# A change to a kernel

A Trainium2 kernel in raw Bass. Each change is traced through the code before it is run; then its result is given, and at the end why.

## The inputs

From the reference program:

~~~python
D_MODEL = 1024
BATCH = 1
SEQ = 512
DEPTH = 2
DEC_BATCH = 8
DEC_SEQ = 16
PAST_LEN = 128
CHUNK = 64
N_A = DEPTH // 2
N_B = DEPTH - N_A
GLA_HEADS = 4
GLA_DK = D_MODEL // 2 // GLA_HEADS
GLA_DV = D_MODEL // GLA_HEADS
GLA_RANK = 16
GLA_TAU = 16.0
GLA_BLOCK = 16
QK_W = GLA_HEADS * GLA_DK
V_W = GLA_HEADS * GLA_DV
GLA_IN = 2 * QK_W + 2 * V_W + GLA_RANK
ATT_HEADS = 16
ATT_KV_HEADS = 2
ATT_GROUP = ATT_HEADS // ATT_KV_HEADS
HEAD_DIM = D_MODEL // ATT_HEADS
KV_W = ATT_KV_HEADS * HEAD_DIM
WINDOW = 128
D_FF = 2816
CONV_W = 3
EPS = 1e-6
kernel_name = 'yoco_gla_swa_sink_convffn_stream_step'
_drawn_inputs = setup_inputs
def setup_inputs(seed: int = 0) -> dict:
    key = jax.random.key(seed)
    ks = jax.random.split(key, 32)
    f32 = jnp.float32
    def nrm(k, shape, scale=1.0):
        return jax.random.normal(k, shape, f32) * scale
    win_rows = min(WINDOW, PAST_LEN)
    return {
        'x_prompt': nrm(ks[0], (BATCH, SEQ, D_MODEL)),
        'x_sample': nrm(ks[1], (DEC_BATCH, DEC_SEQ, D_MODEL)),
        'state_gla': nrm(ks[2], (N_A, DEC_BATCH, GLA_HEADS, GLA_DK, GLA_DV)),
        'cache_k': nrm(ks[3], (DEC_BATCH, win_rows, ATT_KV_HEADS, HEAD_DIM)),
        'cache_v': nrm(ks[4], (DEC_BATCH, win_rows, ATT_KV_HEADS, HEAD_DIM)),
        'state_ffn_conv': nrm(ks[5], (DEPTH, DEC_BATCH, CONV_W - 1, 2 * D_FF)),
        'norm_mix': 1.0 + nrm(ks[6], (DEPTH, D_MODEL), 0.05),
        'norm_ffn': 1.0 + nrm(ks[7], (DEPTH, D_MODEL), 0.05),
        'norm_kv': 1.0 + nrm(ks[8], (D_MODEL,), 0.05),
        'norm_final': 1.0 + nrm(ks[9], (D_MODEL,), 0.05),
        'gla_w_in': nrm(ks[10], (N_A, D_MODEL, GLA_IN), D_MODEL ** -0.5),
        'gla_w_g2': nrm(ks[11], (N_A, GLA_RANK, QK_W), GLA_RANK ** -0.5),
        'gla_b_g2': nrm(ks[12], (N_A, QK_W), 0.1),
        'gla_g_onorm': 1.0 + nrm(ks[13], (N_A, GLA_DV), 0.05),
        'gla_w_out': nrm(ks[14], (N_A, V_W, D_MODEL), V_W ** -0.5),
        'w_kv': nrm(ks[15], (D_MODEL, 2 * KV_W), D_MODEL ** -0.5),
        'att_w_q': nrm(ks[16], (N_B, D_MODEL, ATT_HEADS * HEAD_DIM), D_MODEL ** -0.5),
        'att_sinks': nrm(ks[17], (N_B, ATT_HEADS), 1.0),
        'att_w_o': nrm(ks[18], (N_B, ATT_HEADS * HEAD_DIM, D_MODEL), (ATT_HEADS * HEAD_DIM) ** -0.5),
        'ffn_w_up': nrm(ks[19], (DEPTH, D_MODEL, 2 * D_FF), D_MODEL ** -0.5),
        'ffn_conv_w': nrm(ks[20], (DEPTH, CONV_W, 2 * D_FF), CONV_W ** -0.5),
        'ffn_conv_b': nrm(ks[21], (DEPTH, 2 * D_FF), 0.02),
        'ffn_w_down': nrm(ks[22], (DEPTH, D_FF, D_MODEL), D_FF ** -0.5),
    }
def setup_inputs(seed=0):
    import zlib
    import numpy as np
    out = dict(_drawn_inputs(seed))
    spreads = {}
    factors = {'att_sinks': 8.0, 'ffn_conv_b': 2.986}
    for name, (base, spread) in spreads.items():
        noise = np.random.default_rng([zlib.crc32(name.encode()), seed]).standard_normal(out[name].shape)
        drawn = base * np.exp(spread * noise) if base else spread * noise
        out[name] = __import__('jax').numpy.asarray(drawn.astype(out[name].dtype))
    for name, factor in factors.items():
        out[name] = (out[name] * factor).astype(out[name].dtype)
    return out
~~~

## The kernel

This version passes the check below. Parts that the changes do not touch are left out, as marked.

~~~python
from contextlib import ExitStack
import concourse.bass as bass
from concourse import mybir
ALU = mybir.AluOpType
ACT = mybir.ActivationFunctionType
AX = mybir.AxisListType
F32 = mybir.dt.float32
F32R = mybir.dt.float32r
BF16 = mybir.dt.bfloat16
D = 1024
SEQ = 512
NS, SL = 8, 16
T = SEQ + NS * SL
KT = D // 128
TT = T // 128
HALF = T // 2
# ... lines 17 to 21 left out
NIT = FT // 2
CW = SEQ + 2 + NS * (SL + 2)
CC = CW - 2
NH, HD, KVH, WIN, CH = 16, 64, 2, 128, 64
EPS = 1e-6
def build(nc, A, O):
    ctx = ExitStack()
    with ctx:
        top = [16512]
        def at(name, shape, dt, offset):
            return nc.alloc_sbuf_tensor_at(name, shape, dt, offset=offset)
# ... lines 33 to 43 left out
            top[0] += (n + 31) // 32 * 32
            return o
        def sem(name):
# ... lines 47 to 52 stand in the diff
        DRAW_AREA = top[0]
        DRAW = sb("d_raw", [128, 2, D])
        WH = sb("w_hi", [128, 4, KT, 128], F32R)
        WL = sb("w_lo", [128, 4, KT, 128], F32R)
        d_area = area(4 * 4 * D)
        DH = at("d_hi", [128, 2, D], F32R, d_area)
        DL = at("d_lo", [128, 2, D], F32R, d_area + 8 * D)
        e_area = area(12 * KT * T)
        ident = sb("ident", [128, 128])
        ones = sb("ones", [128, 128])
        RB = sb("rstd_cols", [128, T])
        RT = sb("rstd_rows", [128, TT])
# ... lines 65 to 77 left out
        SSH = sb("head_sq", [128, 20])
# ... lines 79 to 129 left out
        YHF = [at(f"gated_hi_last{j}", [128, T], F32R, fo[0] - size([128, 4, CC], F32) + 4 * CC * j) for j in range(2)]
        YLF = [at(f"gated_lo_last{j}", [128, T], F32R, fo[0] - size([128, 4, CC], F32) + 4 * CC * (2 + j)) for j in range(2)]
        Y = fb("gated", [128, 2, T])
        YH = fb("gated_hi", [128, 2, T], F32R)
        YL = fb("gated_lo", [128, 2, T], F32R)
        TLC = fb("tail_cols", [128, NIT, 4, 18])
# ... lines 136 to 153 left out
        NFB = at("norm_final_rows", [128, D], F32, xs_area + 4 * KT * T)
        FSQ = at("final_squares", [128, D], F32, e_area + 12 * KT * T - 8 * T)
        YO = at("y_rows", [128, TT, D], F32, xs_area)
        PS = ctx.enter_context(nc.psum_tensor("ps", [128, 8, 512], F32))
# ... lines 158 to 164 left out
        full = sem("full")
        free = sem("free")
# ... lines 167 to 170 left out
        dlo = sem("dlo")
# ... lines 172 to 175 left out
        rt_sq = sem("rt_sq")
        rstd = sem("rstd")
# ... lines 178 to 218 left out
        yl = sem("yl")
        st_c = sem("st_c")
        tl_g = sem("tl_g")
        s_str = sem("s_str")
        s_tout = sem("s_tout")
        ysq = sem("ysq")
# ... lines 225 to 232 left out
        s_cache = sem("s_cache")
        s_vs = sem("s_vs")
# ... lines 235 to 240 stand in the diff
        a_sc = sem("a_sc")
        a_chain = sem("a_chain")
# ... lines 243 to 252 left out
        T_GL, T_KQ, T_VR, T_WO = 0, 2, 10, 26
        T_F = [34, 96]
# ... lines 255 to 266 left out
        FFN_UNITS = 6 + 12 * (NIT - 1) + 2 + KT
        U_KV = U_WO + KT + FFN_UNITS
# ... lines 269 to 275 stand in the diff
        RC = [0, 2, 3, 5, 6]
        STATS_READ = [0, U_GL + 2, U_F[0] + 3, U_Q + 1]
        GO = [TT - 1] + list(range(TT - 1))
# ... lines 279 to 290 left out
        def unit(u, n=HALF):
# ... lines 292 to 296 left out
        def round_tile(act, n0, i=0, inc=1):
            p0 = n0 // 2
            act.wait_ge(s_raw[p0 % 2], 16 * (p0 // 2 + 1) + 16 * i)
            half = (n0 % 2) * 128
            act.activation(WH[:, n0 % 4, :, :], WRAW[:, p0 % 2, :, half:half + 128],
                           ACT.Copy).then_inc(hi_done, inc)
        def rest_tile(v, n0, i=0, inc=1):
            p0 = n0 // 2
            half = (n0 % 2) * 128
# ... lines 306 to 321 stand in the diff
                    mm.then_inc(x_free, 1)
            mm.then_inc(full, 1)
        def fm_half(pe, n0, u0, f):
            for k in range(KT):
                for a, (w, x) in enumerate(((WH, XH), (WH, XL), (WL, XH))):
                    mm = pe.matmul(PS[:, 2 * (u0 % 4) + f, 0:HALF], w[:, n0 % 4, k, :],
                                   x[:, k, f * HALF:(f + 1) * HALF],
                                   start=(k == 0 and a == 0), stop=(k == KT - 1 and a == 2))
            return mm
        def tm_unit(pe, n0, u0, groups, i=0, fresh=None, release=False):
            pe.wait_ge(lo_done, n0 + 2 + 4 * i)
            pe.wait_ge(free, u0 - 3 + 8 * i)
            for f, t in enumerate(groups):
                for k in range(KT):
                    if fresh is not None:
                        pe.wait_ge(xl_done, fresh + k + 1)
                    for a, (x, w) in enumerate(((XH, WH), (XH, WL), (XL, WH))):
                        mm = pe.matmul(PS[:, 2 * (u0 % 4) + f, 0:256], x[:, k, 128 * t:128 * t + 128],
                                       w[:, n0 % 4:n0 % 4 + 2, k, :],
                                       start=(k == 0 and a == 0), stop=(k == KT - 1 and a == 2))
                    if release and k < KT - 1:
                        mm.then_inc(x_free, 1)
            mm.then_inc(full, 2 if release else 1)
        def stat_cols(pe, u, norm):
            pe.wait_ge(ss_done, (KT + 1) * norm)
            pe.wait_ge(free, u - 3)
            for f in range(2):
                mm = pe.matmul(PS[:, 2 * (u % 4) + f, 0:HALF], ones[:, :], SS[:, f * HALF:(f + 1) * HALF],
# ... lines 350 to 357 left out
        def root_cols(act, u):
            act.wait_ge(full, u + 1)
            act.activation(halves(RB[:, :]), unit(u), ACT.Sqrt, bias=eps[:, 0:1], scale=1.0 / D).then_inc(rt_sq, 1)
# ... lines 361 to 363 left out
        SSF = sb("final_sums", [128, TT])
# ... lines 365 to 368 left out
        def invert(v, count):
            v.wait_ge(rt_sq, count + 1)
            v.reciprocal(RB[:, :], RB[:, :]).then_inc(rstd, 1)
        def round_x(act, k, vec):
            act.activation(XH[:, k, :], X[:, k, :], ACT.Copy, scale=NW[:, vec + k:vec + k + 1]).then_inc(xh_done, 1)
        def rest_x(v, k, vec, base):
            v.wait_ge(xh_done, base + k + 1)
            v.scalar_tensor_tensor(out=XL[:, k, :], in0=X[:, k, :], scalar=NW[:, vec + k:vec + k + 1],
                                   in1=f32(XH[:, k, :]), op0=ALU.mult, op1=ALU.subtract).then_inc(xl_done, 1)
        def square_x(act, k, norm, k2=None, i=0):
# ... lines 379 to 381 left out
            x = X[:, k, :] if k2 is None else X[:, bass.ds(k2, 1), :].rearrange("p a t -> p (a t)")
            act.activation(SQ[:, k % 2, :], x, ACT.Square).then_inc(sq_done, 1)
        def add_and_resplit(v, n0, u0, vec, base):
            for j in range(KT - 1):
                add_x(v, j, u0 + j)
                rest_tile(v, n0 + 4 + j)
            for k in range(KT - 1):
                rest_x(v, k, vec, base)
            add_x(v, KT - 1, u0 + KT - 1)
            rest_x(v, KT - 1, vec, base)
            rest_tile(v, n0 + 4 + KT - 1)
        def square_and_resplit(act, n0, u0, norm, vec):
            for j in range(KT - 1):
                act.wait_ge(full, u0 + j + 1)
                round_tile(act, n0 + 4 + j)
                act.wait_ge(free, u0 + j + 1)
                square_x(act, j, norm)
            for k in range(KT - 1):
                act.wait_ge(x_free, 2 * (KT - 1) * (n0 // T_AO) + k + 1)
# ... lines 401 to 404 left out
            round_tile(act, n0 + 4 + KT - 1)
# ... lines 406 to 408 left out
        def add_squares(pool, k, norm, i=0):
            n = (KT + 1) * (norm - 1) + k
            pool.wait_ge(sq_done, KT * (norm - 1) + k + 1 + 4 * i)
            pool.wait_ge(ss_done, n + 1 + 4 * i)
            pool.tensor_tensor(SS[:, :], SS[:, :], SQ[:, k % 2, :], ALU.add).then_inc(ss_done, 1)
# ... lines 414 to 431 stand in the diff
                for m, u in enumerate(us):
                    w = u0 + base + u
                    if m == 0:
                        pe.wait_ge(yl, 2 * (NIT * L + i0) + 2 + 2 * i)
                    pe.wait_ge(dlo, 4 * (NIT * L + i0) + m // 2 + 1 + 4 * i)
                    pe.wait_ge(free, w - 3 + 12 * i)
                    for k in range(2):
                        for a, (wt, y) in enumerate(((DH, YH), (DH, YL), (DL, YH))):
# ... lines 440 to 445 stand in the diff
                n = NIT * (L + 1)
                for ms, k in ((range(4), 0), (range(4), 1), (range(4, 8), None)):
                    for m in ms:
                        w = u0 + base + m
                        pe.wait_ge(yl, 2 * n - (1 if k == 0 else 0))
                        if k != 1:
                            pe.wait_ge(dlo, 4 * (n - 1) + m // 2 + 1)
                            pe.wait_ge(free, w - 3)
                        for kk in ([k] if k is not None else [0, 1]):
                            for a, (wt, y) in enumerate(((DH, YHF), (DH, YLF), (DL, YHF))):
                                for f in range(2):
                                    mm = pe.matmul(PS[:, 2 * (w % 4) + f, 0:HALF], wt[:, kk, 128 * m:128 * m + 128],
                                                   y[kk][:, f * HALF:(f + 1) * HALF],
# ... lines 459 to 473 stand in the diff
            pe.wait_ge(free, u0 - 3)
            for n in range(NIT):
                b = 2 * (u0 % 4) + n // 8
                pe.transpose(PS[:, b, 64 * (n % 8):64 * (n % 8) + 64], STR[:, n, :], ident[0:64, 0:64])
            for c in range(4):
                o = 64 * (NIT - 8) + 2 * FT * c
                mm = pe.transpose(PS[:, b, o:o + 2 * FT], CRAW[:, c, :], ident[0:2 * FT, 0:2 * FT])
            mm.then_inc(full, 1)
            step(0, 0, True)
# ... lines 483 to 497 stand in the diff
                w = u0 + u
                if first and j == 0:
                    invert(v, RC[NORM_F[L]])
                    v.wait_ge(rstd, RC[NORM_F[L]] + 1)
# ... lines 502 to 514 stand in the diff
                v.tensor_tensor(UB[:, j, SEQ + 2:CW].rearrange("p (s c) -> p s c", s=NS)[:, :, 2:2 + SL],
                                PS[:, b + 1, nb:HALF].rearrange("p (s c) -> p s c", s=NS),
                                RB[:, SEQ:T].rearrange("p (s c) -> p s c", s=NS), ALU.mult).then_inc(free, inc)
            def tile_col(j, i0, i):
                return (FT if j >= 2 else 0) + j % 2 + 2 * i0 + 2 * i
            def conv_taps(j, i0, i):
# ... lines 521 to 523 left out
                v.scalar_tensor_tensor(out=CB[:, j, :], in0=UB[:, j, 1:1 + CC], scalar=CWT[:, 1, bass.ds(c, 1)],
                                       in1=CB[:, j, :], op0=ALU.mult, op1=ALU.add).then_inc(conv, 1)
                v.wait_ge(conv, 2 * n + 1 + 8 * i)
                v.scalar_tensor_tensor(out=CB[:, j, :], in0=UB[:, j, 2:2 + CC], scalar=CWT[:, 2, bass.ds(c, 1)],
                                       in1=CB[:, j, :], op0=ALU.mult, op1=ALU.add).then_inc(conv, 1)
            def gate(j, i0, i):
# ... lines 530 to 532 left out
                v.tensor_tensor(Y[:, j, 0:SEQ], CB[:, j, 0:SEQ], CB[:, 2 + j, 0:SEQ], ALU.mult)
                a = CB[:, j, SEQ:CC].rearrange("p (s c) -> p s c", s=NS)[:, :, 2:2 + SL]
                b = CB[:, 2 + j, SEQ:CC].rearrange("p (s c) -> p s c", s=NS)[:, :, 2:2 + SL]
                v.tensor_tensor(Y[:, j, SEQ:T].rearrange("p (s c) -> p s c", s=NS), a, b, ALU.mult).then_inc(y_done, 1)
            def rest_y(j, i0, i):
                n = 2 * (NIT * L + i0) + j
                v.wait_ge(yh, n + 1 + 2 * i)
                hi, lo = (YHF[j], YLF[j]) if i0 == NIT - 1 else (YH[:, j, :], YL[:, j, :])
                v.tensor_tensor(lo[:, :] if i0 == NIT - 1 else lo, Y[:, j, :], f32(hi[:, :] if i0 == NIT - 1 else hi),
                                ALU.subtract).then_inc(yl, 1)
            def rest_down(c, i0, i):
                v.wait_ge(dhi, 4 * (NIT * L + i0) + c + 1 + 4 * i)
# ... lines 545 to 558 stand in the diff
                    evac(j, b + u, i, i0, False)
                    if ahead:
                        rest_tile(v, t0 + 4 * i0 + j + 4, i)
                    conv_taps(j, i0, i)
# ... lines 563 to 577 stand in the diff
            def first_step():
# ... lines 579 to 587 stand in the diff
            v.memset(UB[:, :, 0:2], 0.0)
            v.wait_ge(full, u0 + 1)
# ... lines 590 to 594 left out
            v.wait_ge(st_c, L + 1)
            first_step()
# ... lines 597 to 622 stand in the diff
                act.wait_ge(conv, 8 * (NIT * L + i0) + 2 * j + 2 + 8 * i)
                act.activation(CB[:, j, :], CB[:, j, :], ACT.Silu).then_inc(silu, 1)
            def round_y(j, i0, i):
                act.wait_ge(y_done, 2 * (NIT * L + i0) + j + 1 + 2 * i)
                hi = YHF[j][:, :] if i0 == NIT - 1 else YH[:, j, :]
                act.activation(hi, Y[:, j, :], ACT.Copy).then_inc(yh, 1)
            def round_down(c, i0, i):
                act.activation(DH[:, :, 256 * c:256 * c + 256], DRAW[:, :, 256 * c:256 * c + 256],
# ... lines 631 to 642 stand in the diff
                        if j == 3 and not final:
                            round_y(0, i0, i)
                        tile_ahead(j, u0 + b + u)
                        tap0(j, i0, i, u0 + b + u)
                for j, u in zip((0, 1), gu):
                    w = u0 + b + u
                    if first and j == 0:
                        roots(act, u0 + 2)
                    tile_ahead(j, w)
                    if j == 1:
# ... lines 653 to 658 stand in the diff
                    round_y(1, i0, i)
# ... lines 660 to 667 stand in the diff
                    round_y(1, i0, i)
            step(0, 0, True)
# ... lines 670 to 676 stand in the diff
            for m in range(8 if nextnorm is not None else 0):
                square_x(act, m, nextnorm)
# ... lines 679 to 685 stand in the diff
                                   ones[:, 0:4].rearrange("p (a r) -> p a r", a=2), ALU.mult)
                pool.tensor_tensor(to[:, :, 2:18].rearrange("p a (s r) -> p a s r", s=NS),
                                   UB[:, a, SEQ + 2:CW].rearrange("p a (s c) -> p a s c", s=NS)[:, :, :, SL:SL + 2],
# ... lines 689 to 696 stand in the diff
            with pool.Fori(0, NIT - 2) as i:
                step(1, i)
# ... lines 699 to 705 left out
        def tail_stores(sp, L):
            sp.wait_ge(free, U_F[L] + FFN_UNITS)
            for j in range(4):
                tail_store(sp, L, j)
        def tail_store(sp, L, j):
            for o, r in ((O["conv_p"][L, 0], slice(18 * j, 18 * j + 2)),
                         (O["conv_s"][L].rearrange("s r c -> (s r) c"), slice(18 * j + 2, 18 * j + 18))):
                sp.dma_start(o.rearrange("r (h n two c) -> r h n two c", h=2, two=2, c=128)[:, j // 2, :, j % 2, :],
                             TLR[r, :, :]).then_inc(s_tout, 16)
        def ffn_sp(sp, L):
            t0 = T_F[L]
            def step(i0, i):
                for q in range(2):
                    p0 = t0 // 2 + 2 * i0 + q
# ... lines 720 to 724 left out
                if n:
                    sp.wait_ge(dlo, 4 * n + 4 * i)
# ... lines 727 to 780 left out
        def att_pe(pe):
# ... lines 782 to 905 left out
            for n in range(1, NATT + 3):
                if n < NATT:
                    scores(n)
                if n == NATT + 1:
                    pe.wait_ge(lo_done, T_AO + 1)
                    pe.wait_ge(a_ex, NATT - 1)
                    pe.wait_ge(a_ol, 2 * HALF // CH)
# ... lines 913 to 959 left out
        def att_dve(v):
            v.wait_ge(rt_sq, RC[2] + 1)
            v.reciprocal(RT[:, :], RT[:, :]).then_inc(rstd, 1)
            v.wait_ge(rstd, RC[2] + 1)
            for j, groups in enumerate(TMU):
                u = U_KV + j
                v.wait_ge(full, u + 1)
                if j == 1:
                    v.wait_ge(rt_sq, RC[2] + 2)
# ... lines 969 to 987 left out
            v.tensor_tensor(SKT[:, :], SKB[:, :], HB[:, :], ALU.mult).then_inc(sink_v, 1)
# ... lines 989 to 991 left out
            def maxima(n):
# ... lines 993 to 1004 left out
                v.tensor_reduce(m, sc, AX.X, ALU.max, negate=True).then_inc(a_chain, 1)
# ... lines 1006 to 1009 left out
            def normalise(n):
                b = n % 2
                v.wait_ge(a_ex, n + 1)
                v.tensor_tensor(ES[:, b, :], ES[:, b, :], SE[:, b, :], ALU.add).then_inc(a_sum, 1)
                v.wait_ge(a_sum, 2 * n + 1)
                v.reciprocal(ES[:, b, :], ES[:, b, :]).then_inc(a_sum, 1)
# ... lines 1016 to 1018 left out
                v.tensor_tensor(p, p, ES[:, b, :].rearrange("p (j k) -> p j k", k=1).to_broadcast([128, 4, w]), ALU.mult)                    .then_inc(a_p, 1)
# ... lines 1020 to 1031 left out
            v.reciprocal(RB[:, :], RB[:, :]).then_inc(rstd, 1)
            v.wait_ge(rstd, RC[2] + 2)
            for j in range(KT):
# ... lines 1035 to 1050 left out
                v.scalar_tensor_tensor(out=QF[:, j // 2, :, j % 2, :].rearrange("p (a c) q -> p a c q", a=2),
                                       in0=unit(u_q(j)).rearrange("p a (c q) -> p a c q", q=CH),
                                       scalar=HD ** -0.5, in1=RB[:, :].rearrange("p (a c q) -> p a c q", a=2, q=CH),
                                       op0=ALU.mult, op1=ALU.mult).then_inc(free, 1)
# ... lines 1055 to 1069 left out
        def att_act(act):
            load_table(act, ACT.Sqrt)
            act.wait_ge(s_stat, 1)
            act.activation(RT[:, :], PS[:, STAT_ROWS, 0:TT], ACT.Sqrt, bias=eps[:, 0:1], scale=1.0 / D).then_inc(rt_sq, 1)
# ... lines 1074 to 1077 left out
            mm.then_inc(rt_sq, 1)
# ... lines 1079 to 1090 left out
            def exponentials(n):
# ... lines 1092 to 1096 left out
                for j in range(4):
                    c, y = (j % 2, j // 2) if n < NPR else (j // 2, j % 2)
                    act.activation(probs(n, w * j, w), PS[:, score_bank(n) + c, w * y:w * y + w], ACT.Exp,
                                   bias=NM[:, b, j:j + 1], accum_out=ES[:, b, j:j + 1])
                act.activation(SE[:, b, :], SE[:, b, :], ACT.Exp).then_inc(a_ex, 1)
            def to_sbuf(n):
# ... lines 1103 to 1106 left out
                if key_parts(n)[0]:
                    act.activation(PTA[:, b, :], PS[:, prob_bank(0), :], ACT.Copy).then_inc(a_pt, 1)
                else:
                    act.activation(PTB[:, b, 0:256], PS[:, prob_bank(1), 0:256], ACT.Copy).then_inc(a_pt, 1)
            def round_out(n):
                act.wait_ge(a_o, n + 1)
                i_, oh, _ = heads_out(n)
                act.activation(oh, i_, ACT.Copy).then_inc(a_oh, 1)
            act.wait_ge(full, U_KC + 2)
            for n in range(NATT + 4):
# ... lines 1117 to 1119 left out
                    to_sbuf(n - 2)
                if n < NATT:
                    exponentials(n)
# ... lines 1123 to 1169 stand in the diff
        def vector_loads(act):
            vecs = ((0, A["norm_mix"].rearrange("l (k p) -> (l k) p", p=128)),
                    (16, A["norm_ffn"].rearrange("l (k p) -> (l k) p", p=128)),
# ... lines 1173 to 1178 left out
        def front_sp(sp):
# ... lines 1180 to 1193 left out
            sp.dma_start(XSP, X[:, :, :]).then_inc(s_spill, 16)
# ... lines 1195 to 1230 left out
            sp.dma_start(X[:, :, :], XSP).then_inc(s_xback, 16)
# ... lines 1232 to 1236 left out
        def front_pool(pool):
            pool.memset(ident[:, :], 0.0).then_inc(s_setup, 1)
# ... lines 1239 to 1271 left out
            for l, (v, ns, w) in enumerate(views):
                sup = w if l == 0 else 2 * w
                pool.affine_select(out=v, in_=v, compare_op=ALU.is_ge, fill=0.0, base=0,
                                   pattern=[[-sup, ns], [0, w]], channel_multiplier=1).then_inc(s_mask, 1)
# ... lines 1276 to 1279 left out
            for l, (v, ns, w) in list(enumerate(views))[1:]:
                pool.affine_select(out=v, in_=v, compare_op=ALU.is_ge, fill=0.0, base=w - 1,
                                   pattern=[[2 * w, ns], [0, w]], channel_multiplier=-1).then_inc(s_mask, 1)
# ... lines 1283 to 1300 left out
        def front_pe(pe):
            pe.wait_ge(s_setup, 7)
            pe.wait_ge(s_const, 16 * 6)
            pe.transpose(PS[:, 0, 0:NVEC], NRAW[:, :], ident[0:NVEC, 0:NVEC]).then_inc(full, 1)
# ... lines 1305 to 1324 left out
            for k in range(KT):
                if k + 3 < KT:
                    to_columns(k + 3)
                if k == KT - 1:
                    pe.wait_ge(free, U_X + 7)
                    pe.wait_ge(rstd, 2)
# ... lines 1331 to 1376 left out
        def front_dve(v):
# ... lines 1378 to 1381 left out
            for k in range(KT):
                x = x_columns(k)
                v.wait_ge(xh_done, k + 1)
                v.scalar_tensor_tensor(out=XL[:, k, :], in0=x, scalar=NW[:, V_MIX + k:V_MIX + k + 1],
                                       in1=f32(XH[:, k, :]), op0=ALU.mult, op1=ALU.subtract).then_inc(xl_done, 1)
                v.tensor_copy(X[:, k, :], x).then_inc(free, 1)
# ... lines 1388 to 1391 left out
                if k == 3:
                    v.tensor_reduce(EO[:, 0:1], EV[:, :], AX.X, ALU.add).then_inc(dve, 1)
                    v.wait_ge(dve, 1)
                    v.tensor_scalar(EO[:, 1:2], EO[:, 0:1], -1.0, 1.0, ALU.mult, ALU.add).then_inc(dve, 1)
                if k == 4:
                    v.wait_ge(xsq_done, 2 * TT)
                    v.tensor_tensor(RT[:, :], SSH[:, 0:TT], SSH[:, TT:2 * TT], ALU.add).then_inc(xsq_done, 1)
                    rest_tile(v, 2)
                if k == 5:
                    v.wait_ge(rt_sq, 1)
                    v.reciprocal(RT[:, :], RT[:, :]).then_inc(rstd, 1)
                    v.wait_ge(rstd, 1)
                    for t in range(TT):
                        mm = v.tensor_scalar(SS[:, 128 * t:128 * t + 128], ident[:, :], RT[:, t:t + 1], None, ALU.mult)
                    mm.then_inc(rstd, 1)
            rest_tile(v, 3)
            v.wait_ge(full, U_GL + 2)
            v.wait_ge(rt_sq, 2)
            v.tensor_tensor(halves(GLS[0:RANK, :]), PS[0:RANK, 2 * GL_SLOT:2 * GL_SLOT + 2, 0:HALF],
                            halves(RB[0:RANK, :]), ALU.mult).then_inc(free, 3)
# ... lines 1412 to 1492 left out
        def front_act(act):
            def squares(n):
# ... lines 1495 to 1498 left out
                act.activation(SQ[:, n % 2, 0:D // 2], XIN[:, t, D // 2 * f:D // 2 * f + D // 2], ACT.Square,
                               accum_out=SSH[:, n:n + 1]).then_inc(xsq_done, 1)
# ... lines 1501 to 1547 left out
            for n, (g, p) in enumerate(OT_PARTS):
# ... lines 1549 to 1552 left out
                for e in range(2):
                    i_, oh, _ = ot_views(g, p, e)
# ... lines 1555 to 1566 left out
        def vr_group(pe, m):
            n0 = T_VR + 2 * (m // TT)
            t = GO[m % TT]
            pe.wait_ge(lo_done, n0 + 2)
            if m >= 2:
                h, is_v, _ = group(m - 2)
# ... lines 1573 to 1663 left out
        def gla_sums(v, h):
# ... lines 1665 to 1668 left out
            v.tensor_tensor_scan(B16[:, :], M16[:, :], LA[:, h, :], 0.0, ALU.mult, ALU.add).then_inc(cum, 1)
            v.tensor_tensor_scan(B128[:, :], M128[:, :], LA[:, h, :], 0.0, ALU.mult, ALU.add).then_inc(cum, 1)
# ... lines 1671 to 1681 left out
        def gla_operands(v, h):
# ... lines 1683 to 1685 left out
            v.tensor_tensor(qd(s), qd(s), QK[:, H + h, :], ALU.mult).then_inc(prep, 1)
# ... lines 1687 to 1712 left out
        def pool_operands(pool, h):
# ... lines 1714 to 1716 left out
            pool.tensor_tensor(QI[:, s, :], QI[:, s, :], QK[:, H + h, 0:SEQ], ALU.mult).then_inc(prepp, 1)
# ... lines 1718 to 1762 left out
        def gla_dve(v):
            def mask(n):
# ... lines 1765 to 1768 left out
                if g == TT - 1:
                    v.tensor_tensor(AT[:, n % 2, :], PS[:, SC_B, 0:128], MASK[:, 0, :], ALU.mult).then_inc(att, 1)
# ... lines 1771 to 1778 left out
            def after(n):
# ... lines 1780 to 1785 left out
                v.tensor_tensor(r, PS[:, O_B, 0:DV], r, ALU.mult).then_inc(og, 1)
                for x in range(4 if j == 0 else 1):
# ... lines 1788 to 1801 left out
                    else:
                        v.wait_ge(st_done, cnt)
                        v.scalar_tensor_tensor(out=ST[:, :], in0=ST[:, :], scalar=DEC[:, h % 2, j - 1:j],
                                               in1=PS[:, b, 0:DV], op0=ALU.mult, op1=ALU.add).then_inc(st_done, 1)
# ... lines 1806 to 1829 left out
        def gla_act(act):
            def keys(n):
# ... lines 1832 to 1838 left out
                else:
                    act.activation(KTK[:, 2 * (n % 2), :], PS[:, TR_B, 0:128], ACT.Copy).then_inc(kt_done, 1)
# ... lines 1841 to 1878 left out
        def _(sp):
# ... lines 1880 to 1885 left out
        def _(pool):
# ... lines 1887 to 1898 left out
        def _(act):
# ... lines 1900 to 1905 left out
        def _(v):
            front_dve(v)
# ... lines 1908 to 1921 stand in the diff
OUTPUTS = (("y_p", (1, SEQ, D)), ("y_s", (NS, SL, D)), ("gla_p", (1, 1, H, DK, DV)), ("k_p", (1, WIN, KVH, HD)),
           ("v_p", (1, WIN, KVH, HD)), ("conv_p", (2, 1, 2, 2 * DFF)), ("gla_s", (1, NS, H, DK, DV)),
           ("k_s", (NS, WIN, KVH, HD)), ("v_s", (NS, WIN, KVH, HD)), ("conv_s", (2, NS, 2, 2 * DFF)))
def kernel(**inputs):
# ... lines 1926 to 1934 left out
    for i, (name, shape) in enumerate(OUTPUTS):
# ... lines 1936 to 1939 left out
~~~

## The check

Each version is built for the chip and then run in the instruction-level simulator with its race detector on. The run must end, and the outputs must be finite and agree with the reference within bounds. A version can fail by a data race, a semaphore race, a deadlock, NaN or inf, wrong values, a read of memory that it has not written, or a refusal by the build. The simulator fills memory that was never written with NaN and refuses most reads of bytes that still belong to an earlier tile.

## Change 1, to the kernel above

~~~diff
--- before.py
+++ after.py
@@ -47,6 +47,7 @@
             return ctx.enter_context(nc.semaphore(name))
         x_area, xs_area = area(4 * KT * T), area(8 * KT * T)
         X = at("x_res", [128, KT, T], F32, x_area)
+        XR = at("x_rows", [128, KT, TT, 128], F32, x_area)
         XH = at("x_hi", [128, KT, T], F32R, xs_area)
         XL = at("x_lo", [128, KT, T], F32R, xs_area + 4 * KT * T)
         WRAW = sb("w_raw", [128, 2, KT, 256])
@@ -235,6 +236,9 @@
         s_vn = sem("s_vn")
         s_nfb = sem("s_nfb")
         s_y = sem("s_y")
+        y_out = sem("y_out")
+        xr_full = sem("xr_full")
+        xr_free = sem("xr_free")
         azero = sem("azero")
         sink_v = sem("sink_v")
         qz = sem("qz")
@@ -269,7 +273,8 @@
         U_Q, U_KT, U_KC = U_KV + 4, U_KV + 8, U_KV + 10
         U_AO = U_KC + 6
         U_F = [U_WO + KT, U_AO + KT]
-        U_Y = U_F[1] + FFN_UNITS
+        ROW_UNITS = 9
+        U_LAST = U_F[1] + 6 + ROW_UNITS * (NIT - 2)
         XF = [KT, 4 * KT]
         XLF = [KT, 4 * KT]
         NORM_F = [1, 3]
@@ -306,16 +311,17 @@
             v.wait_ge(hi_done, n0 + 1 + 4 * i)
             v.tensor_tensor(WL[:, n0 % 4, :, :], WRAW[:, p0 % 2, :, half:half + 128],
                             f32(WH[:, n0 % 4, :, :]), ALU.subtract).then_inc(lo_done, inc)
-        def fm_tile(pe, n0, u0, i=0, wstep=4, ustep=4, fresh=None, release=False):
+        def fm_tile(pe, n0, u0, i=0, wstep=4, ustep=4, fresh=None, release=False, at=None):
+            slot, need = at or (u0 % 4, u0 - 3)
             pe.wait_ge(lo_done, n0 + 1 + wstep * i)
-            if u0 >= 4:
-                pe.wait_ge(free, u0 - 3 + ustep * i)
+            if need > 0:
+                pe.wait_ge(free, need + ustep * i)
             for k in range(KT):
                 if fresh is not None:
                     pe.wait_ge(xl_done, fresh + k + 1)
                 for a, (w, x) in enumerate(((WH, XH), (WH, XL), (WL, XH))):
                     for f in range(2):
-                        mm = pe.matmul(PS[:, 2 * (u0 % 4) + f, 0:HALF], w[:, n0 % 4, k, :],
+                        mm = pe.matmul(PS[:, 2 * slot + f, 0:HALF], w[:, n0 % 4, k, :],
                                        x[:, k, f * HALF:(f + 1) * HALF],
                                        start=(k == 0 and a == 0), stop=(k == KT - 1 and a == 2))
                 if release and k < KT - 1:
@@ -414,18 +420,33 @@
         def add_x(v, m, u0, i=0, ustep=12, inc=1):
             v.wait_ge(full, u0 + 1 + ustep * i)
             v.tensor_tensor(halves(X[:, m, :]), halves(X[:, m, :]), unit(u0), ALU.add).then_inc(free, inc)
-        def fu(i0):
-            return 0 if i0 == 0 else 6 + 12 * (i0 - 1)
-        def fpos(first, last=False):
-            if last:
-                return [0, 1], list(range(4, 12)), [2, 3]
-            return ([1, 3], None, [4, 5]) if first else ([0, 1], list(range(2, 10)), [10, 11])
+        def ups(L):
+            return ROW_UNITS if L else 12
+        def fu(i0, L):
+            return 0 if i0 == 0 else 6 + ups(L) * (i0 - 1)
+        def fpos(L, first, last=False):
+            if first:
+                return [1, 3], None, [4, 5]
+            if L:
+                return ([0, 1], list(range(4, 9)), [2, 3]) if last else ([0, 1], list(range(2, 7)), [7, 8])
+            return ([0, 1], list(range(4, 12)), [2, 3]) if last else ([0, 1], list(range(2, 10)), [10, 11])
+        def place(L, i0, u):
+            b = U_F[L] + fu(i0, L)
+            if L == 0 or i0 == 0:
+                return (b + u) % 4, b + u - 3
+            if i0 < NIT - 1:
+                p, need = ((0, -2), (1, -2), (2, -1), (0, 1), (3, 0), (1, 2), (0, 4), (2, 3), (3, 5))[u]
+            else:
+                p, need = ((0, -2), (1, -2), (2, -1), (3, 0), (0, 1), (1, 2), (2, 3), (3, 4), (0, 5),
+                           (1, 6), (2, 7), (3, 8), (0, 9), (1, 10), (2, 11), (3, 12))[u]
+            return (U_F[1] + 2 + p) % 4, b + need
         TAILS = (range(6), range(6, NIT))
         def ffn_pe(pe, L):
             t0, u0 = T_F[L], U_F[L]
             def up(js, us, base, i0, i, first):
                 for j, u in zip(js, us):
-                    fm_tile(pe, t0 + 4 * i0 + j, u0 + base + u, i, 4, 12, fresh=XLF[L] if first and j == 0 else None)
+                    fm_tile(pe, t0 + 4 * i0 + j, u0 + base + u, i, 4, ups(L), fresh=XLF[L] if first and j == 0 else None,
+                            at=place(L, i0, u))
                     if first and j == 0:
                         stat_cols(pe, u0 + 2, NORM_F[L])
             def down(base, us, i0, i):
@@ -440,6 +461,20 @@
                             for f in range(2):
                                 mm = pe.matmul(PS[:, 2 * (w % 4) + f, 0:HALF], wt[:, k, 128 * m:128 * m + 128],
                                                y[:, k, f * HALF:(f + 1) * HALF],
+                                               start=(k == 0 and a == 0), stop=(k == 1 and a == 2))
+                    mm.then_inc(full, 1)
+            def rows_down(us, i0, i, at_i0, hi, lo):
+                for t, u in enumerate(us):
+                    slot, need = place(L, at_i0, u)
+                    if t == 0:
+                        pe.wait_ge(yl, 2 * (NIT * L + i0) + 2 + 2 * i)
+                        pe.wait_ge(dlo, 4 * (NIT * L + i0) + 4 + 4 * i)
+                    pe.wait_ge(free, need + ROW_UNITS * i)
+                    for k in range(2):
+                        for a, (y, wt) in enumerate(((hi, DH), (hi, DL), (lo, DH))):
+                            for f in range(2):
+                                mm = pe.matmul(PS[:, 2 * slot + f, :], y[k][:, 128 * t:128 * t + 128],
+                                               wt[:, k, 512 * f:512 * f + 512],
                                                start=(k == 0 and a == 0), stop=(k == 1 and a == 2))
                     mm.then_inc(full, 1)
             def last_down(base):
@@ -459,15 +494,32 @@
                                                    start=(kk == 0 and a == 0), stop=(kk == 1 and a == 2))
                         if k != 0:
                             mm.then_inc(full, 1)
+            def to_rows():
+                for k in range(KT):
+                    if k == 0:
+                        pe.wait_ge(free, u0 + 3)
+                    if k >= 2:
+                        pe.wait_ge(xr_free, k - 1)
+                    b = row_bank(k)
+                    for t in range(TT):
+                        mm = pe.transpose(PS[:, b + t // 4, 128 * (t % 4):128 * (t % 4) + 128],
+                                          X[:, k, 128 * t:128 * t + 128], ident[:, :])
+                    mm.then_inc(xr_full, 1)
+                pe.wait_ge(xr_free, KT)
             def step(i0, i, first=False):
                 final = i0 == NIT - 1
-                gu, du, vu = fpos(first, final)
-                b = fu(i0)
+                gu, du, vu = fpos(L, first, final)
+                b = fu(i0, L)
                 up([0, 1], gu, b, i0, i, first)
+                if L and first:
+                    to_rows()
                 if final:
                     up([2, 3], vu, b, i0, i, first)
                 if du:
-                    down(b, du, i0 - 1, i)
+                    if L:
+                        rows_down(du, i0 - 1, i, i0, [YH[:, k, :] for k in range(2)], [YL[:, k, :] for k in range(2)])
+                    else:
+                        down(b, du, i0 - 1, i)
                 if not final:
                     up([2, 3], vu, b, i0, i, first)
             pe.wait_ge(s_str, 96 * (L + 1))
@@ -483,15 +535,26 @@
             with pe.Fori(0, NIT - 2) as i:
                 step(1, i)
             step(NIT - 1, 0)
-            last_down(fu(NIT - 1) + 12)
-            pe.wait_ge(tl_g, 2 * NIT * (L + 1))
-            for q, ns in enumerate(TAILS):
-                u = u0 + FFN_UNITS - 2 + q
-                pe.wait_ge(free, u - 3)
-                for j, n in enumerate(ns):
-                    mm = pe.transpose(PS[0:72, 2 * (u % 4) + j // 4, 128 * (j % 4):128 * (j % 4) + 128],
-                                      TLC[:, n, :, :].rearrange("p a b -> p (a b)"), ident[:, :])
-                mm.then_inc(full, 1)
+            def tails():
+                pe.wait_ge(tl_g, 2 * NIT * (L + 1))
+                for q, ns in enumerate(TAILS):
+                    slot, need = tail_place(L, q)
+                    pe.wait_ge(free, need)
+                    for j, n in enumerate(ns):
+                        mm = pe.transpose(PS[0:72, 2 * slot + j // 4, 128 * (j % 4):128 * (j % 4) + 128],
+                                          TLC[:, n, :, :].rearrange("p a b -> p (a b)"), ident[:, :])
+                    mm.then_inc(full, 1)
+            if L:
+                tails()
+                rows_down(range(11, 16), NIT - 1, 0, NIT - 1, [x[:, :] for x in YHF], [x[:, :] for x in YLF])
+            else:
+                last_down(fu(NIT - 1, L) + 12)
+                tails()
+        def row_bank(k):
+            return 2 * ((U_F[1] + (0 if k % 2 else 2)) % 4)
+        def tail_place(L, q):
+            u = U_F[0] + FFN_UNITS - 2 + q
+            return place(1, NIT - 1, 9 + q) if L else (u % 4, u - 3)
         def ffn_dve(v, L, last, nextvec, nextx):
             t0, u0 = T_F[L], U_F[L]
             def evac(j, u, i, i0, first):
@@ -502,13 +565,13 @@
                     inc = 2
                 else:
                     inc = 1
-                v.wait_ge(full, w + 1 + 12 * i)
+                v.wait_ge(full, w + 1 + ups(L) * i)
                 if j == 0 and not first:
                     v.wait_ge(tl_g, 2 * (NIT * L + i0) + 2 * i)
                 if j == 0:
                     v.tensor_copy(UB[:, :, SEQ + 2:CW].rearrange("p a (s c) -> p a s c", s=NS)[:, :, :, 0:2],
                                   STC[:, bass.ds(i0 + i, 1), :].rearrange("p o (a s r) -> p (o a) s r", a=4, s=NS))
-                b = 2 * (w % 4)
+                b = 2 * place(L, i0, w - u0 - fu(i0, L))[0]
                 nb = SEQ - HALF
                 v.tensor_tensor(UB[:, j, 2:2 + HALF], PS[:, b, 0:HALF], RB[:, 0:HALF], ALU.mult)
                 v.tensor_tensor(UB[:, j, 2 + HALF:2 + SEQ], PS[:, b + 1, 0:nb], RB[:, HALF:SEQ], ALU.mult)
@@ -545,14 +608,14 @@
                 v.tensor_tensor(DL[:, :, 256 * c:256 * c + 256], DRAW[:, :, 256 * c:256 * c + 256],
                                 f32(DH[:, :, 256 * c:256 * c + 256]), ALU.subtract).then_inc(dlo, 1)
             def gate_tiles(i0, i, first, ahead):
-                b = fu(i0)
-                for j, u in zip((0, 1), fpos(first)[0]):
+                b = fu(i0, L)
+                for j, u in zip((0, 1), fpos(L, first)[0]):
                     evac(j, b + u, i, i0, first)
                     if ahead:
                         rest_tile(v, t0 + 4 * i0 + j + 4, i)
                     conv_taps(j, i0, i)
             def value_tiles(i0, i, vu, ahead, split):
-                b = fu(i0)
+                b = fu(i0, L)
                 for j, u in zip((2, 3), vu):
                     if j == 3 and split:
                         rest_y(0, i0, i)
@@ -563,15 +626,29 @@
                     gate(j - 2, i0, i)
                 if split:
                     rest_y(1, i0, i)
+            def add_rows(t, u, i0, i):
+                slot = place(L, i0, u)[0]
+                v.wait_ge(full, u0 + fu(i0, L) + u + 1 + ROW_UNITS * i)
+                v.tensor_tensor(XR[:, :, t, :], XR[:, :, t, :],
+                                PS[:, 2 * slot:2 * slot + 2, :].rearrange("p b (k c) -> p (b k) c", c=128), ALU.add)\
+                    .then_inc(free, 1)
             def add_down(i0, i, du):
+                if L:
+                    for t, u in enumerate(du):
+                        add_rows(t, u, i0, i)
+                        if t < 2 and i0 == NIT - 1:
+                            rest_y(t, i0, i)
+                    for c in range(4):
+                        rest_down(c, i0, i)
+                    return
                 for m, u in enumerate(du):
-                    add_x(v, m, u0 + fu(i0) + u, i)
+                    add_x(v, m, u0 + fu(i0, L) + u, i)
                     if m < 2 and i0 == NIT - 1:
                         rest_y(m, i0, i)
                     if m % 2:
                         rest_down(m // 2, i0, i)
             def step(i0, i):
-                _, du, vu = fpos(False)
+                _, du, vu = fpos(L, False)
                 gate_tiles(i0, i, False, True)
                 add_down(i0, i, du)
                 value_tiles(i0, i, vu, True, True)
@@ -579,9 +656,9 @@
                 gate_tiles(0, 0, True, True)
                 for c in range(4):
                     rest_down(c, 0, 0)
-                value_tiles(0, 0, fpos(True)[2], True, True)
+                value_tiles(0, 0, fpos(L, True)[2], True, True)
             def last_step():
-                _, du, vu = fpos(False, True)
+                _, du, vu = fpos(L, False, True)
                 gate_tiles(NIT - 1, 0, False, not last)
                 value_tiles(NIT - 1, 0, vu, not last, False)
                 add_down(NIT - 1, 0, du)
@@ -597,26 +674,43 @@
             with v.Fori(0, NIT - 2) as i:
                 step(1, i)
             last_step()
-            b = fu(NIT - 1) + 12
+            b = fu(NIT - 1, L) + 12
+            if L:
+                tail_rows(v, L)
+                v.wait_ge(s_nfb, 16)
+                for t in range(TT + 1):
+                    if t < TT:
+                        add_rows(t, 11 + t, NIT - 1, 0)
+                    if t:
+                        final_row(v, t - 1)
+                return
             for m in range(8):
-                if m == 7 and nextvec is not None:
+                if m == 7:
                     rest_x(v, 6, nextvec, nextx)
                 add_x(v, m, u0 + b + m)
-                if 0 < m < 7 and nextvec is not None:
+                if 0 < m < 7:
                     rest_x(v, m - 1, nextvec, nextx)
-            if nextvec is not None:
-                rest_x(v, 7, nextvec, nextx)
+            rest_x(v, 7, nextvec, nextx)
+            tail_rows(v, L)
+        def tail_rows(v, L):
             for q, ns in enumerate(TAILS):
-                u = u0 + FFN_UNITS - 2 + q
-                v.wait_ge(full, u + 1)
+                slot, need = tail_place(L, q)
+                v.wait_ge(full, U_LAST + 9 + q + 1 if L else U_F[0] + FFN_UNITS - 2 + q + 1)
                 o = TLR[:, ns[0]:ns[-1] + 1, :].rearrange("p n c -> p (n c)")
-                v.tensor_copy(o[:, 0:512], PS[0:72, 2 * (u % 4), :])
-                v.tensor_copy(o[:, 512:128 * len(ns)], PS[0:72, 2 * (u % 4) + 1, 0:128 * len(ns) - 512]).then_inc(free, 1)
+                v.tensor_copy(o[:, 0:512], PS[0:72, 2 * slot, :])
+                v.tensor_copy(o[:, 512:128 * len(ns)], PS[0:72, 2 * slot + 1, 0:128 * len(ns) - 512]).then_inc(free, 1)
+        def final_row(v, t):
+            v.wait_ge(rt_sq, RC[4] + t + 1)
+            v.reciprocal(RT[:, t:t + 1], RT[:, t:t + 1]).then_inc(rstd, 1)
+            v.wait_ge(rstd, RC[4] + t + 1)
+            v.scalar_tensor_tensor(out=YO[:, t, :].rearrange("p (k c) -> p k c", c=128), in0=XR[:, :, t, :],
+                                   scalar=RT[:, t:t + 1], in1=NFB[:, :].rearrange("p (k c) -> p k c", c=128),
+                                   op0=ALU.mult, op1=ALU.mult).then_inc(y_out, 1)
         def ffn_act(act, L, last, nextvec, nextnorm):
             t0, u0 = T_F[L], U_F[L]
             def tap0(j, i0, i, w):
                 c = (FT if j >= 2 else 0) + j % 2 + 2 * i0 + 2 * i
-                act.wait_ge(free, w + 1 + 12 * i)
+                act.wait_ge(free, w + 1 + ups(L) * i)
                 act.activation(CB[:, j, :], UB[:, j, 0:CC], ACT.Identity, scale=CWT[:, 0, bass.ds(c, 1)],
                                bias=CWT[:, 3, bass.ds(c, 1)]).then_inc(t0_done, 1)
             def do_silu(j, i0, i):
@@ -631,12 +725,12 @@
                                ACT.Copy).then_inc(dhi, 1)
             def step(i0, i, first=False, ahead=True):
                 final = i0 == NIT - 1
-                gu, du, vu = fpos(first, final)
-                b = fu(i0)
+                gu, du, vu = fpos(L, first, final)
+                b = fu(i0, L)
                 n = NIT * L + i0
                 def tile_ahead(j, w):
                     if ahead:
-                        act.wait_ge(full, w + 1 + 12 * i)
+                        act.wait_ge(full, w + 1 + ups(L) * i)
                         round_tile(act, t0 + 4 * i0 + j + 4, i)
                 def values():
                     for j, u in zip((2, 3), vu):
@@ -653,6 +747,13 @@
                         do_silu(0, i0, i)
                     tap0(j, i0, i, w)
                 do_silu(1, i0, i)
+                if L and first:
+                    for k in range(KT):
+                        act.wait_ge(xr_full, k + 1)
+                        b_ = row_bank(k)
+                        act.activation(XR[:, k, :, :].rearrange("p t c -> p (t c)"),
+                                       PS[:, b_:b_ + 2, :].rearrange("p b c -> p (b c)")[:, 0:T], ACT.Copy)\
+                            .then_inc(xr_free, 1)
                 if final:
                     values()
                     round_y(0, i0, i)
@@ -660,8 +761,8 @@
                 for c in range(4):
                     if c == 0:
                         act.wait_ge(s_draw, 16 * (n + 1) + 16 * i)
-                    if du:
-                        act.wait_ge(full, u0 + b + du[2 * c + 1] + 1 + 12 * i)
+                    if du and (L == 0 or c == 0):
+                        act.wait_ge(full, u0 + b + du[4 if L else 2 * c + 1] + 1 + ups(L) * i)
                     round_down(c, i0, i)
                 if not final:
                     values()
@@ -670,7 +771,7 @@
             with act.Fori(0, NIT - 2) as i:
                 step(1, i)
             step(NIT - 1, 0, ahead=not last)
-            b = fu(NIT - 1) + 12
+            b = fu(NIT - 1, L) + 12
             for m in range(8 if nextnorm is not None else 0):
                 act.wait_ge(free, u0 + b + m + 1)
                 round_x(act, m, nextvec)
@@ -679,7 +780,7 @@
         def ffn_pool(pool, L):
             u0 = U_F[L]
             def gather(jj, w, i0, i):
-                pool.wait_ge(free, w + 1 + 12 * i)
+                pool.wait_ge(free, w + 1 + ups(L) * i)
                 a = slice(2 * jj, 2 * jj + 2)
                 to = TLC[:, bass.ds(i0 + i, 1), a, :].rearrange("p o a c -> p (o a) c")
                 pool.tensor_tensor(to[:, :, 0:2], UB[:, a, SEQ:SEQ + 2],
@@ -689,8 +790,8 @@
                                    ones[:, 0:4 * NS].rearrange("p (a s r) -> p a s r", a=2, s=NS), ALU.mult)\
                     .then_inc(tl_g, 1)
             def step(i0, i, first=False):
-                gu, du, vu = fpos(first)
-                b = fu(i0)
+                gu, du, vu = fpos(L, first, L == 1 and i0 == NIT - 1)
+                b = fu(i0, L)
                 gather(0, u0 + b + gu[1], i0, i)
                 gather(1, u0 + b + vu[1], i0, i)
             step(0, 0, True)
@@ -1123,47 +1224,27 @@
                 if n == 2:
                     round_tile(act, T_AQ + 4 + KT - 1)
             square_and_resplit(act, T_AO, U_AO, 3, V_FFN + KT)
-        def final_pe(pe):
-            for t in range(TT):
-                u = U_Y + t
-                pe.wait_ge(free, u - 3)
-                for k in range(KT):
-                    if t == 0:
-                        pe.wait_ge(free, U_Y - 2 - KT + k + 1)
-                    mm = pe.transpose(PS[:, 2 * (u % 4) + k // 4, 128 * (k % 4):128 * (k % 4) + 128],
-                                      X[:, k, 128 * t:128 * t + 128], ident[:, :])
-                mm.then_inc(full, 1)
         def final_act(act):
             load_table(act, ACT.Sqrt)
             for t in range(TT):
-                u = U_Y + t
-                act.wait_ge(full, u + 1)
+                act.wait_ge(free, U_LAST + 11 + t + 1)
                 if t:
                     act.wait_ge(ysq, t)
-                act.activation(FSQ[:, :], rows_unit(u), ACT.Square, accum_out=SSF[:, t:t + 1]).then_inc(ysq, 1)
+                act.activation(FSQ[:, :].rearrange("p (k c) -> p k c", c=128), XR[:, :, t, :], ACT.Square,
+                               accum_out=SSF[:, t:t + 1]).then_inc(ysq, 1)
                 act.wait_ge(ysq, t + 1)
                 act.activation(RT[:, t:t + 1], SSF[:, t:t + 1], ACT.Sqrt, bias=eps[:, 0:1], scale=1.0 / D).then_inc(rt_sq, 1)
-        def rows_unit(u):
-            return PS[:, 2 * (u % 4):2 * (u % 4) + 2, :].rearrange("p b c -> p (b c)")
-        def final_dve(v):
-            v.wait_ge(s_nfb, 16)
-            for t in range(TT):
-                u = U_Y + t
-                v.wait_ge(rt_sq, RC[4] + t + 1)
-                v.reciprocal(RT[:, t:t + 1], RT[:, t:t + 1]).then_inc(rstd, 1)
-                v.wait_ge(rstd, RC[4] + t + 1)
-                v.scalar_tensor_tensor(out=YO[:, t, :], in0=rows_unit(u), scalar=RT[:, t:t + 1], in1=NFB[:, :],
-                                       op0=ALU.mult, op1=ALU.mult).then_inc(free, 1)
         def final_sp(sp):
             yp = O["y_p"][0].rearrange("(t p) d -> p t d", p=128)
             ys = O["y_s"].rearrange("s l d -> (s l) d")
-            sp.wait_ge(full, U_F[1] + fu(NIT - 1) + 12)
+            sp.wait_ge(full, U_LAST + 4)
             sp.dma_start(NFB[:, :], A["norm_final"].rearrange("(o n) -> o n", o=1).to_broadcast([128, D])).then_inc(s_nfb, 16)
+            sp.wait_ge(free, U_LAST + 11)
+            for j in range(4):
+                tail_store(sp, 1, j)
             for t in range(TT):
-                sp.wait_ge(free, U_Y + t + 1)
+                sp.wait_ge(y_out, t + 1)
                 sp.dma_start(yp[:, t, :] if t < TT - 1 else ys, YO[:, t, :]).then_inc(s_y, 16)
-                if t < 4:
-                    tail_store(sp, 1, t)
             sp.wait_ge(s_y, 16 * TT)
             sp.wait_ge(s_tout, 2 * 128)
             sp.wait_ge(s_out, 16 * N_OUT)
@@ -1908,14 +1989,12 @@
             ffn_dve(v, 0, False, V_KV, XF[0] + KT)
             att_dve(v)
             ffn_dve(v, 1, True, None, 0)
-            final_dve(v)
         @block.tensor
         def _(pe):
             front_pe(pe)
             ffn_pe(pe, 0)
             att_pe(pe)
             ffn_pe(pe, 1)
-            final_pe(pe)
 INPUTS = ("x_prompt", "x_sample", "state_gla", "cache_k", "cache_v", "state_ffn_conv", "norm_mix", "norm_ffn",
           "norm_kv", "norm_final", "gla_w_in", "gla_w_g2", "gla_b_g2", "gla_g_onorm", "gla_w_out", "w_kv", "att_w_q",
           "att_sinks", "att_w_o", "ffn_w_up", "ffn_conv_w", "ffn_conv_b", "ffn_w_down")
~~~

### Trace

1. The hunks, in order.
- `XR` is a second view on `x_area`, [128, 8, 5, 128] F32.
- New semaphores are `y_out`, `xr_full` and `xr_free`.
- `U_Y` goes; `ROW_UNITS = 9` and `U_LAST` come.
- `fm_tile` gains `at=(slot, need)`.
- `ups`, `fu`, `fpos` and `place` become layer dependent.
- PE: `rows_down` writes token-major units, `to_rows` transposes X, `tails` moves before the last rows in layer 1, and `row_bank` and `tail_place` are added.
- DVE: `evac` takes its slot from `place`; `add_rows`, `tail_rows` and `final_row` are added.
- ACT: eight PSUM copies into `XR` and new full waits before `round_down`.
- Pool: new gather positions and strides.
- Final: `final_pe` and `final_dve` go, `final_act` squares `XR`, and `final_sp` has new waits.

2. Sizes. D_FF 2816 gives FT = 22, NIT = 11, T = 640, TT = 5, CC = 656. `X[:, k, :]` and `XR[:, k, :, :]` are both 2560 bytes at the same offset, so `XR` adds no space. Writing XR[k] destroys X[k] and nothing else.

3. Unit counts in layer 1, relative to U = U_F[1]: first step 0..5, middle steps from 6, 15, ..., 78 (nine of nine units), last step from 87. `U_LAST` = U + 6 + 81 = U + 87, which agrees. The last step holds gates 0,1, values 2,3, rows 4..8, tails 9,10, rows 11..15. PE issues `full` in that order. DVE frees in the same order: `gate_tiles`, `value_tiles`, `add_down`, `tail_rows`, then `add_rows(t, 11 + t)`.

4. Does a reused PSUM slot have a sufficient wait? With p counted from U+2, the first step's units 0..5 use p = 2,3,0,1,2,3. Middle step, base b:
- u0 on p0: last user b-4 (first trip) or the previous u6 = b-3. Needs free b-2; given -2.
- u1 on p1: b-3 or b-4; given -2.
- u2 on p2: b-2; given -1.
- u3 on p0 after u0: given 1.
- u4 on p3 after b-1: given 0.
- u5 on p1 after u1: 2. u6 on p0 after u3: 4. u7 on p2 after u2: 3. u8 on p3 after u4: 5.
The slots do not depend on i, and the wait adds 9i. The pattern repeats over trips 0 to 8.

5. Last step: u0..u3 on p0..p3 follow b-3, b-4, b-2, b-1 with needs -2, -2, -1, 0. From u4 to u15 each follows the unit four earlier: needs 1..12. All hold. `tail_place(1, q)` gives units 9 and 10, and `tail_rows` waits for full `U_LAST + 9 + q + 1`, the same units. Layer 0 still resolves to `(b + u) % 4, b + u - 3`. `need > 0` is the old `u0 >= 4`.

6. `to_rows`. Even k uses the slot of unit 2, odd k that of unit 0. `pe.wait_ge(free, u0 + 3)` needs units 0, 1 and 2; the first `evac` increments by 2, after `invert` waited for the ACT root that reads unit 2. k >= 2 waits xr_free k-1, which is copy k-2. Five transposes fill 640 columns over two banks, and ACT copies `[:, 0:T]`. Unit 4 shares the odd slot; `pe.wait_ge(xr_free, KT)` stands in front of it. DVE's unit 3 sits in another slot.

7. Is X still needed, or unordered, when ACT writes `XR`? ACT writes row k after `xr_full` k+1, so PE has read X[k]. PE had seen DVE's frees from after the X adds and resplit. ACT's own reads in `round_x` and `square_x` are waited on through XL and the sums feeding unit 2. The first DVE `add_rows` waits for a `full` issued after all eight `xr_free`, so the copies are complete.

8. Could PE's wait in `to_rows` and ACT's position make a cycle? ACT reaches the copies after `do_silu(1)`, which needs DVE evacuations of units 1 and 3 and `rest_tile`s fed by ACT's earlier rounds. PE issued both units before `to_rows`. DVE then waits `dhi`, issued after the copies. No cycle.

9. `rows_down`: stationary y[k] is [128, 128 tokens], moving wt[k] is [128, 512], both F32R, and each output fills one bank. The three products hi·DH, hi·DL and lo·DH match the old split. Merging `(b k)` gives feature b*512 + k*128 + c, which matches the XR index. The wait `dlo` 4(NIT·L+i0)+4 takes all four chunks, needed because every unit reads all 1024 columns.

10. May DH, DL or YH be overwritten early? ACT waits once, at c = 0, for `du[4]`: unit 6 in the middle, 8 in the last step. That is the fifth row unit, after which PE reads none of DH, DL or YH for that block. Matmuls complete in program order by the Trainium skill's TensorE page. `round_y(0)` follows in `values()`. DVE writes DL after five `add_rows`. In the last step ACT writes YHF, laid over CB, not YH; both `round_y` calls come before the c loop, so DVE's `rest_y(1)` after t = 1 does not wait on unit 8.

11. Same-engine read after write on XR, which the Trainium skill's VectorE page says DRAIN does not cover. Middle `add_rows(t=4)` is unit b-3; PE's first wait on `free` in the next step is free b-2, so the `full` DVE later waits on carries that completion. For the last rows, t=0 (u11) needs 8 > u4, and t=4 (u15) needs 12 > u8. `final_row(t-1)` waits for `rt_sq` of row t-1, which ACT gives after `free` U_LAST+11+t. The row then added is a different slice.

12. Pool: gathers use units 0,1 and 7,8 in the middle, 2,3 last, with stride 9. In layer 1 that is free b+4, so the tails' `tl_g` 44 arrives before rows 11..15 are needed. A later value such as the old [10,11] would have waited on the tails themselves; the third argument to `fpos` avoids it.

13. Final stage. NFB covers the start of XL; SP waits full U_LAST+4, the last tile that reads XH and XL. YO covers XH exactly, 20480 bytes, written later still. FSQ lies in the last 5120 bytes of the 61440-byte area, while PE still reads YHF and YLF. Those end before `gated` begins, followed by at least 15360 + 3168 bytes of Y, YH, YL and TLC. If that allocator stays within `e_area`, as its left-out lines must show, no overlap arises. Rows stored wait `y_out`; tails stored wait free U_LAST+11, after TLR is written. `rt_sq` starts from RC[4] = 6 as before.

14. Layer 0's TLR stores against layer 1's `tail_rows`: the ordering wait is in left-out lines, so it stays open, though the write still follows all the middle steps.

15. Nothing traced fails. The riskiest new access is the in-place `XR` copy over X with borrowed PSUM slots; `xr_full`, `free >= u0 + 3` and the final `xr_free` wait close it. The remaining doubt is the hidden overlays and the three-dimensional `accum_out` square. The forecast is a pass.

Verdict before the run: it passes the check (chance of passing: 82 in 100).

### Result

The version passed the check. It also gave the right result on a Trainium2 chip.

## Why change 1 passed

A near version read memory that it had not written, or went out of bounds:

~~~text
RuntimeError: Attempt to read data for sbuf tensor x_rows_50 (id: 7) accessed memory that's potentially conflicting with
  - x_res_49 (line 32, 
~~~

From that version to this one:

~~~diff
--- before.py
+++ after.py
@@ -752,5 +752,6 @@
                         act.wait_ge(xr_full, k + 1)
                         b_ = row_bank(k)
-                        act.activation(X[:, k, :], PS[:, b_:b_ + 2, :].rearrange("p b c -> p (b c)")[:, 0:T], ACT.Copy)\
+                        act.activation(XR[:, k, :, :].rearrange("p t c -> p (t c)"),
+                                       PS[:, b_:b_ + 2, :].rearrange("p b c -> p (b c)")[:, 0:T], ACT.Copy)\
                             .then_inc(xr_free, 1)
                 if final:
~~~

`X` and `XR` are two names for one area: `at("x_res", ...)` and `at("x_rows", ...)` both start at `x_area`. The residual is held by feature under `X`. `to_rows` then transposes each k into PSUM, and ACT stores it back by token.

The store names `XR[:, k, :, :]`. Over eight trips it writes 8 × 2560 = 20480 bytes per partition, the whole view, before `add_rows` first reads `XR[:, :, t, :]`. The order is held by `xr_full` k+1 before each copy and by `pe.wait_ge(xr_free, KT)` before PE goes on to the units that `add_rows` waits for.

The near version differs only in the output name, `X[:, k, :]`. Its bytes, values and semaphores are the same, but the area still belonged to x_res. A read through `x_rows_50` was refused as conflicting with `x_res_49`. The reader is likely `add_rows`, since the message names no instruction.

The deciding rule is that in the simulator, for most reads, a byte must be read under the name that last wrote it. It comes from the check and the message, not from a skill page. The address is the same either way, so the near fault looks like one of the checker only (not run on a chip).

The trace in hindsight. Steps 6 to 8 carried the forecast, closing the order of the in-place copy. They and step 15 left out the point the near version shows: the store must be made under `XR`. Step 2 treats the two names only as equal bytes.

Step 12 is false in "the third argument to `fpos` avoids it": without it layer 1 gives `[7, 8]`, so the gather waits for free b+9, met by rows 4..8, which precede the tails; no cycle arises.

Step 10 ("laid over CB"), step 13 (the `e_area` overlays) and step 14 (layer 0's TLR stores) rest on left-out lines; parts of step 7 do too. The pass settles these for the simulator, and the three-dimensional `accum_out` square as well; the correct chip run agrees.

To carry over. When a change lays a second tensor name over a live area and converts it in place, check that every byte is stored under the new name before the first read under it, as well as that semaphores order the stores.
